# A change to a kernel

A Trainium2 kernel in raw Bass. Each change is traced through the code before it is run; then its result is given, and at the end why.

## The inputs

From the reference program:

~~~python
D_MODEL = 2048
BATCH = 1
SEQ = 256
DEPTH = 1
MLA_HEADS = 8
MLA_Q_RANK = 512
MLA_KV_RANK = 256
MLA_NOPE_DIM = 128
MLA_ROPE_DIM = 64
MLA_QK_DIM = MLA_NOPE_DIM + MLA_ROPE_DIM
MLA_V_DIM = 128
MLA_WIDTH = MLA_HEADS * MLA_V_DIM
ROPE_THETA = 10000.0
Q_BLOCK = 128
NEG_INF = -1e30
GLA_HEADS = 4
GLA_VALUE_DIM = D_MODEL // 2
GLA_KEY_DIM = GLA_VALUE_DIM // 2
GLA_HEAD_K = GLA_KEY_DIM // GLA_HEADS
GLA_HEAD_V = GLA_VALUE_DIM // GLA_HEADS
GLA_GATE_RANK = 16
GLA_GATE_TAU = 16.0
GLA_CHUNK = 64
MIX_WIDTH = MLA_WIDTH + GLA_VALUE_DIM
IN_SPLITS = (MLA_Q_RANK, MLA_KV_RANK, MLA_ROPE_DIM,
             GLA_KEY_DIM, GLA_KEY_DIM, GLA_VALUE_DIM, GLA_GATE_RANK, GLA_VALUE_DIM)
IN_COLS = sum(IN_SPLITS)
D_FF = -(-8 * D_MODEL // (3 * 256)) * 256
N_MOD = 6
RMS_EPS = 1e-6
N_MEM = 256
NSA_HEADS = 16
NSA_GROUPS = 4
NSA_HPG = NSA_HEADS // NSA_GROUPS
HEAD_DIM = 64
NSA_WIDTH = NSA_HEADS * HEAD_DIM
KV_WIDTH = NSA_GROUPS * HEAD_DIM
CMP_LEN = 32
CMP_STRIDE = 16
def setup_inputs(seed=0):
    out = dict(first_inputs(seed))
    for name, value in second_inputs(seed + 1).items():
        if name != "x":
            out[name + "_2"] = value
    return out
def setup_inputs(seed=0):
    import zlib
    import numpy as np
    out = dict(_drawn_inputs(seed))
    spreads = {}
    factors = {'g_pre_mix': 2.747,
     'g_post_mix': 4.431,
     'g_q': 8.0,
     'g_kv': 7.691,
     'g_gla': 15.135,
     'g_pre_ffn': 4.171,
     'g_post_ffn': 18.768,
     'rel_bias_2': 2.868,
     'ln_mix_pre_2': 4.563,
     'ln_mix_post_2': 4.875,
     'ln_x_pre_2': 5.249,
     'ln_x_post_2': 14.878,
     'ln_mem_2': 3.442,
     'ln_ffn_pre_2': 3.566,
     'ln_ffn_post_2': 17.056,
     'cmp_pe_2': 24.174,
     'pool_scale_2': 5.413}
    for name, (base, spread) in spreads.items():
        noise = np.random.default_rng([zlib.crc32(name.encode()), seed]).standard_normal(out[name].shape)
        drawn = base * np.exp(spread * noise) if base else spread * noise
        out[name] = __import__('jax').numpy.asarray(drawn.astype(out[name].dtype))
    for name, factor in factors.items():
        out[name] = (out[name] * factor).astype(out[name].dtype)
    return out
~~~

## The kernel

This version passes the check below. Parts that the changes do not touch are left out, as marked.

~~~python
from contextlib import ExitStack, contextmanager
import numpy as np
import concourse.bass as bass
from concourse import mybir
F32 = mybir.dt.float32
F32R = mybir.dt.float32r
I32 = mybir.dt.int32
U32 = mybir.dt.uint32
ACT = mybir.ActivationFunctionType
ALU = mybir.AluOpType
AX = mybir.AxisListType
P = 128
SEQ, D, RB = 256, 2048, 2
KT = D // P
EPS = 1e-6
NEG = -1e30
MH, QR, KVR, NOPE, ROPE, VD = 8, 512, 256, 128, 64, 128
QKD = NOPE + ROPE
HALF = ROPE // 2
GH, GK, GV, CH = 4, 128, 256, 64
GKEY, GVAL, GR = GH * GK, GH * GV, 16
NCH = SEQ // CH
Z_CQ, Z_CKV, Z_KR = 0, QR, QR + KVR
Z_QG = Z_KR + ROPE
Z_KG = Z_QG + GKEY
Z_VG = Z_KG + GKEY
Z_AG = Z_VG + GVAL
Z_RG = Z_AG + GR
ZW = Z_RG + GVAL
ZCH = [(Z_VG + 640, 400), (Z_QG, GKEY), (Z_KG, GKEY), (Z_VG, 320), (Z_VG + 320, 320), (0, 416), (416, 416), (Z_RG, 512), (Z_RG + 512, 512)]
ZN = len(ZCH)
NH, NG, HD = 16, 4, 64
HPG = NH // NG
KVW = NG * HD
CL, CS, CHID = 32, 16, 128
# ... lines 36 to 38 left out
PG, PGW = 4, 256
# ... lines 40 to 52 left out
POOL_BANK = (2, 3, 6, 7)
def unit(u):
    i, r, par = u // 4, (u % 4) // 2, u % 2
    return 8 * (i // 4) + 4 * par + i % 4, i, par, r
XH, XD = 4, 128
DFF = 5632
FN = DFF // 512
# ... lines 60 to 82 stand in the diff
MAGIC = 12582912.0
C_ID, C_TRI, C_REV, C_ONE, C_FLIP, C_MASK, C_INVF = 0, 128, 256, 384, 512, 640, 1024
C_OWN = C_INVF + HALF
# ... lines 86 to 113 left out
class Slabs:
    def __init__(self):
# ... lines 116 to 121 stand in the diff
        r, n = self.raw, self.lin
        self.i, self.i0, self.praw, self.plin = i, i0, praw, plin
        yield
        assert self.raw == r + praw and self.lin == n + plin, (self.raw - r, self.lin - n)
        self.i = None
        self.praw = self.plin = 0
        self.raw += praw * (count - 1)
        self.lin += plin * (count - 1)
    def plus(self, value, per):
        return value if self.i is None else self.i * per + (value - self.i0 * per)
    def raws(self, ahead=0):
# ... lines 133 to 141 stand in the diff
    def __init__(self, eng, sem):
        self.eng, self.sem, self.n = eng, sem, 0
    def __call__(self, ins):
        self.n += 1
        ins.then_inc(self.sem, 1)
        self.eng.wait_ge(self.sem, self.n)
TURNS = [("mem", 8, 2), ("x", 8, 1), ("cq", 2, 2), ("ckv", 1, 2), ("o", 8, 0), ("f1", 8, 1), ("z2", 8, 2),
         ("att", 4, 0), ("y", 8, 0), ("xq", 8, 2), ("xo", 2, 0), ("f2", 8, 2)]
TURN_N = {name: n for name, n, _ in TURNS}
TURN0 = {name: sum(m[1] for m in TURNS[:k]) for k, (name, _, _) in enumerate(TURNS)}
# ... lines 152 to 154 left out
LOW = {"cq", "ckv"}
GAINED = {name for name, _, kind in TURNS if kind == 1}
NORMS = ["x", "mem", "cq", "ckv", "o", "f1", "y1", "z2", "mix", "xq", "xo", "f2", "y2"]
POST = ["o", "y1", "mix", "xo", "y2"]
CHUNKS = [("xkv", 2), ("zin", ZN), ("uq", 3), ("uv", 2), ("wout", 4), ("zin2", 2 * Z2N), ("mix", 4), ("xq", 1), ("xo", 4)]
# ... lines 160 to 166 stand in the diff
def added(name, chunk=3, blocks=RB):
    return 4 * RB * POST.index(name) + RB * chunk + blocks
def build(nc, A, out):
    ctx = ExitStack()
    with ctx:
        named = {}
        def S(name):
            if name not in named:
                named[name] = ctx.enter_context(nc.semaphore(name))
            return named[name]
# ... lines 177 to 181 left out
        def at(name, shape, offset, dt=F32):
            return nc.alloc_sbuf_tensor_at(name, shape, dt, offset=offset)
        raw = sb("raw", [P, 4, 2048])
        wh = sb("wh", [P, 2, 2048], F32R)
        wl = sb("wl", [P, 2, 2048], F32R)
        X = sb("X", [P, RB, D])
# ... lines 188 to 198 left out
        CON = sb("CON", [P, CONST_W])
        vT = sb("vT", [P, P])
        bT = sb("bT", [P, P])
        modA = sb("modA", [P, 4, KT])
        cT = sb("cT", [P, KT])
# ... lines 204 to 207 left out
        mtmp = sb("mtmp", [P, KT])
# ... lines 209 to 216 left out
        Z = at("Z", [P, RB, ZW], zb)
        Z2 = at("Z2", [P, RB, Z2W], zb)
        ROWB = at("ROWB", [P, RB, D], zb)
        MEM = at("MEM", [P, RB, D], xt0)
        XS = at("XS", [P, KT, SEQ], zb + 4 * 4096)
        HROW = at("HROW", [P, RB, 512], zb + 4 * 4096)
        SIL = at("SIL", [P, RB, 512], zb + 4 * 5120)
        JUNK = at("JUNK", [P, D], zb + 4 * 8192)
        TMP = at("TMP", [P, 2, 512], zb + 4 * 10240)
# ... lines 226 to 229 left out
        ACC = at("ACC", [P, D], zb + 4 * 13408)
        ACC2 = at("ACC2", [P, D], zb + 4 * 9216)
        JUNK2 = at("JUNK2", [P, D], zb + 4 * 11264)
        wgu = at("wgu", [GR + 1, GKEY], zb + 4 * 11264)
        aT = at("aT", [GR + 1, SEQ], zb + 4 * 12288)
# ... lines 235 to 237 left out
        XN = at("XN", [P, RB, D], xt1)
# ... lines 239 to 242 left out
        PB = [ctx.enter_context(nc.psum_tensor(f"bank{b}", [P, 512], F32)) for b in range(8)]
        ident = CON[:, C_ID:C_ID + P]
        tri = CON[:, C_TRI:C_TRI + P]
        rev = CON[:, C_REV:C_REV + P]
        ones = CON[:, C_ONE:C_ONE + P]
        flip = CON[:, C_FLIP:C_FLIP + P]
        mask3 = CON[:, C_MASK:C_MASK + 3 * P]
        invf = CON[:, C_INVF:C_INVF + HALF]
        own = CON[:, C_OWN:C_OWN + 8]
        V_PRE_MIX, V_PRE_FFN, V_LN_MIX, V_LN_X, V_LN_MEM, V_LN_FFN, V_C, V_GQ, V_GKV, V_PS = (
# ... lines 253 to 259 stand in the diff
            return ap.bitcast(F32)
        la = at("la", [P, RB, GKEY], misc)
        qdT = at("qdT", [P, GH, SEQ], misc)
        kiT = at("kiT", [P, GH, SEQ], misc + 4 * 1024)
        eb = at("eb", [P, RB, GKEY], zb + 4 * 8192)
        attT = at("attT", [P, GH, RB, P], zb + 4 * 8192)
        einv = at("einv", [P, RB, GKEY], zb + 4 * 9216)
        kd = at("kd", [P, RB, GKEY], zb + 4 * 10240)
        states = at("states", [P, GH, 3, GV], misc + 4 * 2048)
        decay = sb("decay", [P, GH, NCH])
        ggla = at("ggla", [P, GV], zb + 4 * 12544)
# ... lines 271 to 320 left out
        W = {k: kview(A[k], None) for k in (
            "w_ada", "w_in", "w_uq", "w_uk", "w_uv", "w_out", "w_ffn_gate", "w_ffn_up", "w_ffn_down", "w_in_2",
            "w_br_attn_2", "w_br_pool_2", "w_mix_out_2", "w_xq_2", "w_xkv_2", "w_xo_2", "w_gate_2", "w_up_2",
            "w_down_2")}
        wpool = A["w_pool_2"].rearrange("g (t p) n -> p g t n", p=P)
        block = ctx.enter_context(nc.Block())
        slab_done, hi_made, slab_used, chunk_out = S("slab_done"), S("hi_made"), S("slab_used"), S("chunk_out")
        landed = [S(f"slab_landed{k}") for k in range(4)]
        @block.sync
        def _(sp):
            st = Slabs()
            def slab(src, parts, linear=True):
                r = st.raw
                if r >= 4:
                    sp.wait_ge(slab_done, st.raws(-3))
                n = int(np.prod(parts))
                dst = raw[:, r % 4, 0:n]
                if len(parts) == 2:
                    dst = dst.rearrange("p (t n) -> p t n", t=parts[0])
                if len(parts) == 3:
                    dst = dst.rearrange("p (g t n) -> p g t n", g=parts[0], t=parts[1])
                sp.dma_start(dst, src).then_inc(landed[r % 4], 16)
                st.next(linear)
            def ada(v, k):
                slab(W["w_ada"][:, k, v * D:(v + 1) * D], (D,), False)
            def cols(w, s, c0, width):
                slab(W[w][:, 4 * s:4 * s + 4, c0:c0 + width], (4, width))
            def load(name, dst, src, **how):
                sp.dma_start(dst, src, **how).then_inc(S(name), 16)
# ... lines 350 to 353 left out
            for name, n in (("g_pre_mix", 16), ("g_pre_ffn", 16), ("ln_mix_pre_2", 16), ("ln_x_pre_2", 16),
                            ("ln_mem_2", 16), ("ln_ffn_pre_2", 16), ("c", 16), ("g_q", 4), ("g_kv", 2),
                            ("pool_scale_2", 8)):
                load("vec_in", VROW[at_row:at_row + n, :], A[name].rearrange("(t p) -> t p", p=P))
                at_row += n
            load("vec_in", BROW[0:96, :], A["b_ada"].rearrange("(t p) -> t p", p=P))
# ... lines 360 to 387 stand in the diff
            for n in range(ZR):
                cols("w_in", z_slab(n)[1], *ZCH[z_slab(n)[0]])
                if n == ADA_SHIFT[0]:
                    bias_row(2)
                if n in ADA_SHIFT:
# ... lines 393 to 403 left out
            sp.wait_ge(S("gla_o"), GH)
# ... lines 405 to 501 left out
        def _(act):
            st = Slabs()
            def f(out_, in_, func, name, **kw):
                act.activation(out_, in_, func, **kw).then_inc(S(name), 1)
            def hi(width=2048):
                act.wait_ge(landed[st.raw % 4], st.landed())
                if st.lin >= 2:
                    act.wait_ge(slab_used, st.lins(-1))
                act.activation(wh[:, st.lin % 2, 0:width], raw[:, st.raw % 4, 0:width], ACT.Copy).then_inc(hi_made, 1)
                st.next()
            def skip(n=1):
                for _ in range(n):
                    st.next(False)
            def root_table():
                act.activation(rooted[:, :], eps[:, :], ACT.Sqrt)
            def norm_stats(name, src, n, ready=None, junk=JUNK):
                j = NORMS.index(name)
                for r in range(RB):
                    if ready is not None:
                        act.wait_ge(S("x_added"), added(ready, blocks=r + 1))
                    act.wait_ge(S("squared"), RB * j + r) if j + r else None
                    f(junk[:, 0:n], src(r), ACT.Square, "squared", accum_out=nstat[:, j, 0, r:r + 1])
                act.wait_ge(S("squared"), RB * j + RB)
                f(nstat[:, j, 1, :], nstat[:, j, 0, :], ACT.Sqrt, "rooted", scale=1.0 / n, bias=eps[:, 0:1])
# ... lines 526 to 564 left out
            def chunk_evac(c, dst, width, scale=1.0, done=None, it=None):
                act.wait_ge(slab_used, done)
                for r in range(RB):
                    act.activation(dst(r), PB[2 * (c % 2) + r][:, 0:width], ACT.Copy, scale=scale(r) if callable(scale) else scale)\
                        .then_inc(chunk_out, 1)
# ... lines 570 to 579 left out
            for b in range(TURN_N["x"]):
                g = TURN0["x"] + b
                act.wait_ge(S("turned"), g + 1)
                f(XS[:, 2 * b:2 * b + 2, :].rearrange("p t n -> p (t n)"), PB[turn_bank("x", b)][:, :], ACT.Copy, "turn_free")
            norm_stats("mem", lambda r: MEM[:, r, :], D)
# ... lines 585 to 591 stand in the diff
                                             bias=modA[:, 0, kt:kt + 1])
                    ins.then_inc(S("turn_hi"), 1)
            mem_scale = lambda r: nstat[:, NORMS.index("mem"), 2, r:r + 1]
            def z_evac(c, done):
                c0, width = ZCH[c]
                act.wait_ge(slab_used, done)
# ... lines 598 to 605 stand in the diff
                if i == 5:
                    act.wait_ge(S("rooted_inv"), NORMS.index("mem") + 1)
                    act.wait_ge(slab_used, 4)
                    for r in range(RB):
                        act.activation(TMP[:, r, :], PB[4 + r][:, :], ACT.Copy, scale=mem_scale(r)).then_inc(chunk_out, 1)
                if i == 6:
                    for b in range(2):
# ... lines 613 to 621 stand in the diff
                    h_hi(1)
                if i == 1:
                    act.wait_ge(slab_used, 8)
# ... lines 625 to 639 stand in the diff
            def gate_log():
                act.wait_ge(S("gla_f"), 4)
                for r in range(RB):
                    f(kd[:, r, :], einv[:, r, :], ACT.Ln, "log1p", bias=one[:, 0:1])
# ... lines 644 to 655 left out
            def qk_out():
                for k in range(4):
                    act.wait_ge(S("qk_turned"), k + 1)
                    dst = (qdT, kiT)[k % 2]
                    f(dst[:, 2 * (k // 2):2 * (k // 2) + 2, :].rearrange("p h n -> p (h n)"), PB[QK_BANK[k]][:, :], ACT.Copy,
                      "qk_out")
            def gla_squares(h):
                act.wait_ge(S("gla_o"), h + 1)
                for r in range(RB):
                    if h + r:
                        act.wait_ge(S("gla_sq"), RB * h + r)
                    f(JUNK2[:, 0:GV], PB[4 + h][:, GV * r:GV * r + GV], ACT.Square, "gla_sq",
                      accum_out=gst[:, 0, h, r:r + 1])
            def latent(name):
                c0, n = {"cq": (Z_CQ, QR), "ckv": (Z_CKV, KVR)}[name]
# ... lines 671 to 701 stand in the diff
            hi()
            turn_hi("cq", XTh, gain=vT[:, V_GQ:V_GQ + 4])
            z_evac(ZN - 1, st.lin - 1)
            turn_hi("ckv", XTh, 4, gain=vT[:, V_GKV:V_GKV + 2])
# ... lines 706 to 720 left out
            for c in range(2):
                act.wait_ge(S("v_made"), c + 1) if c == 0 else act.wait_ge(slab_used, st.lins())
                for r in range(RB):
                    act.activation(vrow[:, r, 512 * c:512 * c + 512], PB[2 * ((CHUNK0["uv"] + c) % 2) + r][:, :],
                                   ACT.Copy).then_inc(chunk_out, 1)
# ... lines 726 to 1019 left out
        def _(pe):
# ... lines 1021 to 1065 left out
            def slab_mm(banks, kts, width, first, last, lhs=None, row_done=None, row_free=None):
                hi_t, lo_t = lhs or (XTh, XTl)
                pe.wait_ge(slab_done, st.raws(1))
                n = len(kts)
                w = [t[:, st.lin % 2, 0:n * width].rearrange("p (t n) -> p t n", t=n) for t in (wh, wl)]
                for r in range(RB):
                    if row_free is not None:
                        pe.wait_ge(chunk_out, row_free + r + 1)
                    for q, k in enumerate(kts):
                        rows = slice(P * r, P * r + P)
                        out_ = PB[banks[r]][:, 0:width]
                        pe.matmul(out_, hi_t[:, k, rows], w[0][:, q, :], start=first and q == 0, stop=False)
                        pe.matmul(out_, hi_t[:, k, rows], w[1][:, q, :], start=False, stop=False)
                        mm = pe.matmul(out_, lo_t[:, k, rows], w[0][:, q, :], start=False, stop=last and q == n - 1)
                    if row_done and r == 0:
                        mm.then_inc(S(row_done), 1)
                mm.then_inc(slab_used, 1)
                st.next()
# ... lines 1084 to 1101 left out
            ALL = list(range(KT))
            def mod_sum(v):
                pe.wait_ge(slab_done, st.raws())
                pe.wait_ge(S("mod_ready"), v + 5)
                for k in range(KT):
                    mm = pe.matmul(PB[7][:, k:k + 1], ACC2[:, P * k:P * k + P], ones[:, 0:1], start=True, stop=True)
                mm.then_inc(S("mod_sum"), 1)
# ... lines 1109 to 1118 left out
            pe.transpose(PB[0][:, 0:126], VROW[0:126, :], ident[0:126, 0:126]).then_inc(S("vec_turned"), 1)
            pe.transpose(PB[1][:, 0:96], BROW[0:96, :], ident[0:96, 0:96]).then_inc(S("vec_turned"), 1)
            pe.wait_ge(S("rel_bias_in"), 32)
            pe.transpose(PB[2][0:BUCKETS, 0:NH], rb16[:, :], ident[0:NH, 0:NH]).then_inc(S("rel_turned"), 1)
            pe.wait_ge(S("rel_turned_out"), 1)
            pe.matmul(PB[3][0:NH, 0:SEQ], rbT[:, :], onehot[:, :], start=True, stop=True).then_inc(S("rel_made"), 1)
# ... lines 1125 to 1151 stand in the diff
                    for b in range(2):
                        for k in range(2):
                            for r in range(RB):
                                h = 2 * b + k
# ... lines 1156 to 1163 stand in the diff
                if i == 2:
                    pe.wait_ge(S("xk_out"), 2)
# ... lines 1166 to 1188 stand in the diff
                for bank, within in ((6, tri), (4, rev)):
                    for r in range(RB):
                        pe.matmul(PB[bank + r][:, :], within, la[:, r, :], start=True, stop=True).then_inc(S("cum"), 1)
# ... lines 1192 to 1198 left out
            def qk_turn():
# ... lines 1200 to 1202 left out
                for b in range(4):
                    c0 = (Z_QG, Z_KG)[b % 2]
# ... lines 1205 to 1210 left out
            def gla_scores():
                pe.wait_ge(S("qk_out"), 4)
                for b in range(2):
                    for k in range(2):
                        for r in range(RB):
                            h, rows = 2 * b + k, slice(P * r, P * r + P)
# ... lines 1217 to 1219 left out
            def state_adds(pair):
# ... lines 1221 to 1225 left out
                for m in range(6 * pair, 6 * pair + 6):
                    h, n = m // 3, m % 3
                    rows = slice(CH * (n % 2), CH * (n % 2) + CH)
# ... lines 1229 to 1233 left out
            def gla_out(h):
                pe.wait_ge(S("stated"), 3 * GH)
                pe.wait_ge(S("att_masked"), 2)
                for r in range(RB):
# ... lines 1238 to 1240 left out
                    for n in range(2 * r, 2 * r + 2):
                        if n:
                            q = CH * (n % 2)
                            mm = pe.matmul(PB[4 + h][q:q + CH, GV * r:GV * r + GV], qdT[:, h, CH * n:CH * n + CH],
                                           states[:, h, n - 1, :], start=False, stop=n % 2 == 1,
                                           skip_group_check=True)
                mm.then_inc(S("gla_o"), 1)
            for n in range(ZR):
                c, s = z_slab(n)
                if s == 0:
                    pe.wait_ge(chunk_out, RB * (CHUNK0["zin"] + c - 1))
# ... lines 1252 to 1277 stand in the diff
                    pe.wait_ge(chunk_out, RB * (CHUNK0["zin"] + 8))
# ... lines 1279 to 1284 stand in the diff
            pe.wait_ge(S("gla_done"), RB * GH)
            pe.wait_ge(slab_done, st.raws(1))
            w = [t[:, st.lin % 2, :].rearrange("p (t n) -> p t n", t=2) for t in (wh, wl)]
            for b in range(4):
                for k in range(2):
                    h = 2 * b + k
                    o = PB[4 + b][:, SEQ * k:SEQ * k + SEQ]
                    for t in range(2):
                        cols = slice(NOPE * h, NOPE * h + NOPE)
# ... lines 1294 to 1299 left out
            pe.wait_ge(slab_done, st.raws(1))
            w = [t[:, st.lin % 2, :].rearrange("p (t n) -> p t n", t=2) for t in (wh, wl)]
            for c in range(2):
                n = CHUNK0["uv"] + c
                pe.wait_ge(chunk_out, RB * (n - 1))
                for r in range(RB):
                    o, rows = PB[2 * (n % 2) + r][:, :], slice(P * r, P * r + P)
                    for t in range(2):
                        cols = slice(512 * c, 512 * c + 512)
# ... lines 1309 to 1678 left out
        def _(dve):
            st = Slabs()
            link = Chain(dve, S("dve_step"))
            def tt(out_, a, b, op):
                return dve.tensor_tensor(out_, a, b, op)
            def lo(width=2048):
                dve.wait_ge(hi_made, st.lins(1))
                tt(wl[:, st.lin % 2, 0:width], raw[:, st.raw % 4, 0:width], f32(wh[:, st.lin % 2, 0:width]),
                   ALU.subtract).then_inc(slab_done, 1)
                st.next()
# ... lines 1689 to 1711 left out
            def acc_zero():
                dve.memset(ACC[:, :], 0.0).then_inc(S("acc_zero"), 1)
# ... lines 1714 to 1816 left out
            for q, part in enumerate(TWO_PI_PARTS):
                src, dst = ((a, m), (m, a), (a, m))[q]
                link(dve.scalar_tensor_tensor(dst, t, -part, src, ALU.mult, ALU.add))
            link(dve.tensor_scalar(m[:, :, 0, :], m[:, :, 0, :], np.pi / 2, None, ALU.add))
            dve.tensor_scalar(ang[:, :, :, :], m, 3.1415925, -3.1415925, ALU.min, ALU.max).then_inc(S("angle"), 1)
            for k in range(2):
                dve.wait_ge(S("vec_turned"), k + 1)
                n = (126, 96)[k]
                dve.tensor_copy((vT, bT)[k][:, 0:n], PB[k][:, 0:n]).then_inc(S("vec_out"), 1)
            dve.wait_ge(S("rel_turned"), 1)
            dve.tensor_copy(rbT[:, :], PB[2][0:BUCKETS, 0:NH]).then_inc(S("rel_turned_out"), 1)
            dve.wait_ge(S("rel_made"), 1)
# ... lines 1829 to 1855 stand in the diff
                                                ALU.mult, ALU.add)
                    ins.then_inc(S("gained"), 1)
            def h_lo(q):
                for b in (2 * q, 2 * q + 1):
                    dve.wait_ge(S("gained"), b + 1)
                    dve.wait_ge(S("turn_hi"), HI0["x"] + b + 1)
# ... lines 1862 to 1906 stand in the diff
                for r in range(RB):
                    q = Z[:, r, Z_QG:Z_KG]
                    dve.scalar_tensor_tensor(q, q, GK ** -0.5, eb[:, r, :], ALU.mult, ALU.mult).then_inc(S("decayed"), 1)
            def k_decayed():
                for r in range(RB):
                    k = Z[:, r, Z_KG:Z_VG]
                    dve.wait_ge(S("edec_out"), r + 1)
                    tt(kd[:, r, :], k, kd[:, r, :], ALU.mult).then_inc(S("k_decayed"), 1)
                    dve.wait_ge(S("k_decayed"), r + 1)
                    tt(k, k, einv[:, r, :], ALU.mult).then_inc(S("decayed"), 1)
            def masked():
                for b in range(2):
                    dve.wait_ge(S("gla_scored"), b + 1)
                    for k in range(2):
                        for r in range(RB):
                            ins = dve.copy_predicated(attT[:, 2 * b + k, r, :], tri.bitcast(U32),
                                                      PB[6 + b][:, SEQ * k + P * r:SEQ * k + P * r + P])
                    ins.then_inc(S("att_masked"), 1)
            def state_steps(pair):
                dve.wait_ge(S("state_add"), pair + 1)
                for m in range(6 * pair, 6 * pair + 6):
# ... lines 1928 to 1932 left out
                    else:
                        dve.wait_ge(S("stated"), m)
                        dve.scalar_tensor_tensor(states[:, h, n, :], states[:, h, n - 1, :], decay[:, h, n:n + 1], src,
                                                 ALU.mult, ALU.add).then_inc(S("stated"), 1)
            def r_gained(half):
                dve.wait_ge(chunk_out, RB * (CHUNK0["zin"] + 8 + half))
                for r in range(RB):
                    c0 = Z_RG + 512 * half
                    gate = Z[:, r, c0:c0 + 512].rearrange("p (h v) -> p h v", h=2)
                    tt(gate, gate, ggla[:, :].unsqueeze(1).broadcast_to([P, 2, GV]), ALU.mult).then_inc(S("r_gained"), 1)
            for n in range(ZR):
# ... lines 1944 to 1964 stand in the diff
                    norm_inv("ckv")
                if n == ADA_SHIFT[0]:
                    dve.wait_ge(S("bias_in"), 16)
                if n in ADA_SHIFT:
# ... lines 1969 to 1979 left out
            for h in range(GH):
                for r in range(RB):
                    v, g = Z_VG + GV * h, Z_RG + GV * h
                    dve.scalar_tensor_tensor(Z[:, r, v:v + GV], PB[4 + h][:, GV * r:GV * r + GV], gst[:, 2, h, r:r + 1],
                                             Z[:, r, g:g + GV], ALU.mult, ALU.mult).then_inc(S("gla_done"), 1)
# ... lines 1985 to 2408 left out
    A = {name: nc.dram_tensor(f"in_{name}", a.shape, mybir.dt.from_np(a.dtype), kind="ExternalInput").ap()
         for name, a in host.items()}
# ... lines 2411 to 2414 left out
~~~

## The check

Each version is built for the chip and then run in the instruction-level simulator with its race detector on. The run must end, and the outputs must be finite and agree with the reference within bounds. A version can fail by a data race, a semaphore race, a deadlock, NaN or inf, wrong values, a read of memory that it has not written, or a refusal by the build. The simulator fills memory that was never written with NaN and refuses most reads of bytes that still belong to an earlier tile.

## Change 1, to the kernel above

~~~diff
--- before.py
+++ after.py
@@ -60,23 +60,23 @@
 FN_ADA = KT // 4
 ZK = 4
 ZR = 4 * (ZN - ZK) + 4
-ADA_SHIFT = (1, 2, 3) + tuple(range(5, 18))
-ADA_NEXT = {ZR - 6: 1, ZR - 5: 2, ZR - 4: 1, ZR - 3: 1, ZR - 2: 1, ZR - 1: 1}
+ADA_SHIFT = (2, 3) + tuple(range(5, 19))
+ADA_NEXT = {ZR - 5: 2, ZR - 4: 1, ZR - 3: 1, ZR - 2: 1, ZR - 1: 1}
 next_row = {n: sum(ADA_NEXT[m] for m in ADA_NEXT if m < n) for n in ADA_NEXT}
 ADA_FIRST = sum(ADA_NEXT.values())
 XKV = [(i // 4, i % 4) for i in range(8)]
-def half_steps(h):
-    name = "xz"[h]
-    steps = [("a", 0), ("a", 1)] if h == 0 else []
-    for i in range(8):
-        ahead = () if h == 0 and i == 7 else range(2 * i + 2, 2 * i + 4) if h == 0 else range(2 * i, 2 * i + 2)
-        if h and i == 7:
-            steps += [("a", k) for k in ahead] + [(name, i)]
-        else:
-            steps += [(name, i)] + [("a", k) for k in ahead]
-    return steps
+def interleaved(slabs, rows, first, each):
+    steps = [("ada", k) for k in range(first)]
+    k = first
+    for i in range(slabs - 1):
+        steps.append(("slab", i))
+        steps += [("ada", k + m) for m in range(each)]
+        k += each
+    return steps + [("ada", m) for m in range(k, rows)] + [("slab", slabs - 1)]
+STAGES = [interleaved(8, 16, 2, 2), interleaved(8, 8, 0, 1), interleaved(4, 8, 0, 2)]
+MOD_READY = (4, 4, 6, 8)
 def z_slab(n):
-    return (2 + n // 2, 2 + n % 2) if n < 4 else (3 + n // 4, n % 4)
+    return (n, 3) if n < 4 else (3 + n // 4, n % 4)
 BUCKETS, MAXD = 32, 2048
 REL_W = SEQ + P
 TWO_PI_PARTS = (6.28125, 0.0019350051879882812, 3.019916050561733e-07)
@@ -116,6 +116,7 @@
         self.raw = self.lin = 0
         self.i = None
         self.i0 = self.praw = self.plin = 0
+        self.more = [0] * 4
     @contextmanager
     def loop(self, i, count, praw, plin, i0=0):
         assert praw % 4 == 0 and plin % 2 == 0
@@ -133,9 +134,10 @@
         return self.plus(self.raw + ahead, self.praw)
     def lins(self, ahead=0):
         return self.plus(self.lin + ahead, self.plin)
-    def landed(self):
-        return self.plus(16 * (self.raw // 4 + 1), 4 * self.praw)
-    def next(self, linear=True):
+    def landed(self, transfers=1):
+        return self.plus(16 * (self.raw // 4 + self.more[self.raw % 4] + transfers), 4 * self.praw)
+    def next(self, linear=True, transfers=1):
+        self.more[self.raw % 4] += transfers - 1
         self.raw += 1
         self.lin += linear
 class Chain:
@@ -160,7 +162,7 @@
 CHUNK0 = {name: sum(n for _, n in CHUNKS[:k]) for k, (name, _) in enumerate(CHUNKS)}
 def turn_bank(name, b):
     if name in LOW:
-        return 2 + (TURN0[name] + b) % 2
+        return (TURN0[name] + b) % 2
     if name == "y":
         return (0, 1, 2, 3, 2, 3, 4, 5)[b]
     return 4 + (b % 4 if name in WIDE else (TURN0[name] + b) % 2)
@@ -253,7 +255,7 @@
             0, 16, 32, 48, 64, 80, 96, 112, 116, 118)
         mod_at = PB[1][:, 496:512]
         def z_banks(c):
-            return (2 * c, 2 * c + 1) if c < ZK else (2 * (c % 2), 2 * (c % 2) + 1)
+            return (2 * c, 2 * c + 1) if c < ZK else (2 - 2 * (c % 2), 3 - 2 * (c % 2))
         def state_at(h, n):
             return (6 + h // 2, h % 2) if n == 1 else (4 + h % 2, n // 2)
         def f32(ap):
@@ -360,28 +362,32 @@
             load("rel_bias_in", rb16[:, :], A["rel_bias_2"])
             load("rel_bias_in", onehot[:, :], A["onehot"])
             load("x_in", X[:, :, :], A["x"].rearrange("(r p) n -> p r n", p=P))
-            def ada_half(h, k):
+            def ada_half(k):
                 rows = W["w_ada"][:, k, 0:2 * D].rearrange("p (v n) -> p v n", v=2)
-                slab(rows[:, :, 1024 * h:1024 * h + 1024], (2, 1024), False)
+                slab(rows[:, :, 0:1024], (2, 1024), False)
+            def ada_quarter(q, k):
+                rows = [W["w_ada"][:, 2 * k + t, 0:2 * D].rearrange("p (v n) -> p v n", v=2)[:, :, 512 * q:512 * q + 512]
+                        for t in range(2)]
+                sp.wait_ge(slab_done, st.raws(-3))
+                for t in range(2):
+                    dst = raw[:, st.raw % 4, 1024 * t:1024 * t + 1024].rearrange("p (v n) -> p v n", v=2)
+                    sp.dma_start(dst, rows[t]).then_inc(landed[st.raw % 4], 16)
+                st.next(False, 2)
             def xkv(n):
                 c, s = XKV[n]
                 cols("w_xkv_2", s, 512 * c, 512)
-            for h in range(2):
-                for what, i in half_steps(h):
-                    if what == "a":
-                        ada_half(h, i)
-                    elif what == "x":
-                        xkv(i)
-                    else:
-                        cols("w_in", i % 2, *ZCH[i // 2])
-                    if (what, i) == ("z", 3):
-                        sp.wait_ge(S("rel_row"), 1)
-                        sp.wait_ge(S("angle"), 1)
-                        load("gla_in", wgu[0:GR, :], A["w_gate_up"])
-                        load("gla_in", wgu[GR:GR + 1, :], A["b_gate"].rearrange("(a n) -> a n", a=1))
-                        load("gla_in", ggla[:, :], A["g_gla"].partition_broadcast(P))
-            for i in range(4):
-                cols("w_in", 2 + i % 2, *ZCH[i // 2])
+            for what, i in STAGES[0]:
+                ada_half(i) if what == "ada" else xkv(i)
+            for what, i in STAGES[1]:
+                ada_quarter(2, i) if what == "ada" else cols("w_in", i % 2, *ZCH[i // 2])
+                if (what, i) == ("slab", 3):
+                    sp.wait_ge(S("rel_row"), 1)
+                    sp.wait_ge(S("angle"), 1)
+                    load("gla_in", wgu[0:GR, :], A["w_gate_up"])
+                    load("gla_in", wgu[GR:GR + 1, :], A["b_gate"].rearrange("(a n) -> a n", a=1))
+                    load("gla_in", ggla[:, :], A["g_gla"].partition_broadcast(P))
+            for what, i in STAGES[2]:
+                ada_quarter(3, i) if what == "ada" else cols("w_in", 2, *ZCH[i])
             def bias_row(v):
                 sp.wait_ge(S("acc_zero"), 1 if v == 2 else 2)
                 load("bias_in", ACC[0:1, :], A["b_ada"][v * D:(v + 1) * D].rearrange("(a n) -> a n", a=1))
@@ -585,7 +591,7 @@
             act.wait_ge(S("angle"), 1)
             f(cs[:, :, :, :], ang[:, :, :, :], ACT.Sin, "sines")
             def h_hi(q):
-                act.wait_ge(S("mod_ready"), 4 * (q // 2) + 4)
+                act.wait_ge(S("mod_ready"), MOD_READY[q])
                 for b in (2 * q, 2 * q + 1):
                     for kt in (2 * b, 2 * b + 1):
                         ins = act.activation(XTh[:, kt, :], XS[:, kt, :], ACT.Identity, scale=modA[:, 1, kt:kt + 1],
@@ -598,8 +604,8 @@
                 for r in range(RB):
                     act.activation(Z[:, r, c0:c0 + width], PB[z_banks(c)[r]][:, 0:width], ACT.Silu if c0 >= Z_RG else ACT.Copy)\
                         .then_inc(chunk_out, 1)
-            for what, i in half_steps(0)[3:]:
-                if what == "a":
+            for what, i in STAGES[0][3:]:
+                if what == "ada":
                     skip()
                     continue
                 hi()
@@ -613,9 +619,9 @@
                         act.wait_ge(S("xk_turned"), b + 1)
                         f(xkT[:, 2 * b:2 * b + 2, :].rearrange("p h n -> p (h n)"), PB[2 + b][:, :], ACT.Copy, "xk_out")
             h_hi(0)
-            for what, i in half_steps(1):
-                if what == "a":
-                    skip()
+            for what, i in STAGES[1]:
+                if what == "ada":
+                    st.next(False, 2)
                     continue
                 hi(4 * ZCH[i // 2][1])
                 if i == 0:
@@ -625,15 +631,16 @@
                     for r in range(RB):
                         act.activation(xv[:, r, :], PB[6 + r][:, :], ACT.Copy, scale=mem_scale(r)).then_inc(chunk_out, 1)
             h_hi(2)
-            for i in range(4):
-                hi(4 * ZCH[i // 2][1])
-                if i == 0:
-                    h_hi(3)
-            z_evac(0, st.lin - 2)
+            for what, i in STAGES[2]:
+                if what == "ada":
+                    st.next(False, 2)
+                else:
+                    hi(4 * ZCH[i][1])
+            h_hi(3)
             def gate_small():
                 for r in range(RB):
                     act.wait_ge(S("gate_in"), r + 1)
-                    f(eb[:, r, :], PB[2 + r][:, :], ACT.Abs, "gla_f")
+                    f(eb[:, r, :], PB[r][:, :], ACT.Abs, "gla_f")
                 act.wait_ge(S("gla_f"), 2)
                 for r in range(RB):
                     f(einv[:, r, :], eb[:, r, :], ACT.Exp, "gla_f", scale=-1.0)
@@ -671,31 +678,31 @@
                 return lambda r: Z[:, r, c0:c0 + n]
             for n in range(ZR):
                 hi(4 * ZCH[z_slab(n)[0]][1])
-                if n in (1, 3):
-                    z_evac(1 + n // 2, st.lin - 2)
-                if n % 4 == 1 and n > 4:
+                if 2 <= n < 6:
+                    z_evac(n - 2, st.lin - 2)
+                elif n % 4 == 1 and n > 6:
                     z_evac(2 + n // 4, st.lin - 2)
                 skip((n in ADA_SHIFT) + ADA_NEXT.get(n, 0))
-                if n == 3:
+                if n == 4:
                     gate_small()
-                if n == 4:
+                if n == 5:
                     gate_log()
-                if n == 6:
+                if n == 7:
                     decays()
-                if n == 7:
+                if n == 8:
                     decays_left()
-                if n == 8:
+                if n == 9:
                     decay_whole()
-                if n == 9:
+                if n == 10:
                     qk_out()
-                if n == 17:
+                if n == 18:
                     gla_squares(0)
                     gla_squares(1)
-                if n == 18:
+                    for name, width in (("cq", QR), ("ckv", KVR)):
+                        norm_stats(name, latent(name), width, junk=JUNK2[:, 512:1024])
+                if n == 19:
                     gla_squares(2)
                     gla_squares(3)
-                    for name, width in (("cq", QR), ("ckv", KVR)):
-                        norm_stats(name, latent(name), width, junk=JUNK2[:, 512:1024])
                 if n == 20:
                     for name in ("cq", "ckv"):
                         norm_rows(name, latent(name), latent(name), RB)
@@ -1125,27 +1132,37 @@
             turn("mem", lambda r, k: MEM[:, r, P * k:P * k + P], lambda: pe.wait_ge(S("mem_in"), 16))
             turned_ready("mem")
             turn("x", lambda r, k: XN[:, r, P * k:P * k + P], lambda: pe.wait_ge(S("normed"), RB))
-            def mod_parts(h):
+            def mod_half():
                 pe.wait_ge(slab_done, st.raws())
                 for v in range(2):
                     for k in range(8):
                         c0 = 1024 * v + P * k
-                        mm = pe.matmul(mod_at[:, 8 * v + k:8 * v + k + 1], (ACC, JUNK)[h][:, c0:c0 + P], ones[:, 0:1], start=h == 0,
-                                       stop=True, skip_group_check=True)
+                        mm = pe.matmul(mod_at[:, 8 * v + k:8 * v + k + 1], ACC[:, c0:c0 + P], ones[:, 0:1], start=True, stop=True,
+                                       skip_group_check=True)
                     mm.then_inc(S("mod_sum"), 2)
+            def mod_quarter(q):
+                pe.wait_ge(slab_done, st.raws())
+                for v in range(2):
+                    for k in range(4):
+                        o = mod_at[:, 8 * (q - 2) + 4 * v + k:8 * (q - 2) + 4 * v + k + 1]
+                        for par in range(2):
+                            c0 = 1024 * par + 512 * v + P * k
+                            mm = pe.matmul(o, (JUNK, ACC)[q - 2][:, c0:c0 + P], ones[:, 0:1], start=False, stop=par == 1,
+                                           skip_group_check=True)
+                    mm.then_inc(S("mod_sum"), 1)
             def xkv(n):
                 c, s = XKV[n]
                 slab_mm((4 + 2 * c, 5 + 2 * c), ALL[4 * s:4 * s + 4], 512, s == 0, s == 3, lhs=(MTh, MTl))
             pe.wait_ge(S("rel_row"), 1)
             pe.wait_ge(S("vec_out"), 2)
-            for what, i in half_steps(0):
-                if what == "a":
+            for what, i in STAGES[0]:
+                if what == "ada":
                     st.next(False)
                     continue
                 if i == 0:
                     turned_ready("x")
                 if i == 7:
-                    mod_parts(0)
+                    mod_half()
                 xkv(i)
                 if i == 5:
                     pe.wait_ge(chunk_out, RB)
@@ -1156,8 +1173,8 @@
                                 mm = pe.transpose(PB[2 + b][:, SEQ * k + P * r:SEQ * k + P * r + P],
                                                   TMP[:, r, XD * h:XD * h + XD], ident)
                         mm.then_inc(S("xk_turned"), 1)
-            for what, i in half_steps(1):
-                if what == "a":
+            for what, i in STAGES[1]:
+                if what == "ada":
                     st.next(False)
                     continue
                 c, s = i // 2, i % 2
@@ -1166,23 +1183,28 @@
                 if i == 6:
                     pe.wait_ge(chunk_out, RB * 2)
                 if i == 7:
-                    mod_parts(1)
+                    mod_quarter(2)
                 pe.wait_ge(S("x_lo"), 2 * s + 2)
                 slab_mm(z_banks(c), ALL[4 * s:4 * s + 4], ZCH[c][1], s == 0, False)
-            for i in range(4):
-                c, s = i // 2, 2 + i % 2
-                pe.wait_ge(S("x_lo"), 2 * s + 2)
-                slab_mm(z_banks(c), ALL[4 * s:4 * s + 4], ZCH[c][1], False, s == 3)
+            pe.wait_ge(S("x_lo"), 6)
+            for what, i in STAGES[2]:
+                if what == "ada":
+                    st.next(False)
+                    continue
+                if i == 3:
+                    mod_quarter(3)
+                slab_mm(z_banks(i), ALL[8:12], ZCH[i][1], False, False)
+            pe.wait_ge(S("x_lo"), 8)
             def a_turn():
-                pe.wait_ge(chunk_out, RB * 4)
-                for r in range(RB):
-                    mm = pe.transpose(PB[2][0:GR, P * r:P * r + P], Z[:, r, Z_AG:Z_RG], ident)
+                pe.wait_ge(chunk_out, RB * 3)
+                for r in range(RB):
+                    mm = pe.transpose(PB[0][0:GR, P * r:P * r + P], Z[:, r, Z_AG:Z_RG], ident)
                 mm.then_inc(S("a_turned"), 1)
             def gate():
                 pe.wait_ge(S("gla_in"), 48)
                 pe.wait_ge(S("a_out"), 2)
                 for r in range(RB):
-                    pe.matmul(PB[2 + r][:, :], aT[:, P * r:P * r + P], wgu[:, :], start=True, stop=True).then_inc(S("gate_in"), 1)
+                    pe.matmul(PB[r][:, :], aT[:, P * r:P * r + P], wgu[:, :], start=True, stop=True).then_inc(S("gate_in"), 1)
             def cumulated():
                 pe.wait_ge(S("log_a"), RB)
                 pe.wait_ge(chunk_out, RB * 6)
@@ -1252,26 +1274,26 @@
                 slab_mm(z_banks(c), ALL[4 * s:4 * s + 4], ZCH[c][1], s == 0, s == 3)
                 for _ in range((n in ADA_SHIFT) + ADA_NEXT.get(n, 0)):
                     st.next(False)
-                if n == 0:
+                if n == 1:
                     a_turn()
-                if n == 1:
+                if n == 2:
                     gate()
-                if n == 4:
+                if n == 5:
                     cumulated()
-                if n == 6:
+                if n == 7:
                     decayed_whole()
-                if n == 7:
+                if n == 8:
                     qk_turn()
-                if n == 9:
+                if n == 10:
                     gla_scores()
-                if n == 11:
+                if n == 12:
                     state_adds(0)
-                if n == 13:
+                if n == 14:
                     state_adds(1)
-                if n == 15:
+                if n == 16:
                     gla_out(0)
                     gla_out(1)
-                if n == 16:
+                if n == 17:
                     gla_out(2)
                     gla_out(3)
                 if n == 22:
@@ -1279,6 +1301,7 @@
                     turn("cq", lambda r, k: Z[:, r, Z_CQ + P * k:Z_CQ + P * k + P], lambda: pe.wait_ge(S("normed"), RB * 2))
             turn("ckv", lambda r, k: Z[:, r, Z_CKV + P * k:Z_CKV + P * k + P], lambda: pe.wait_ge(S("normed"), RB * 3))
             turned_ready("ckv")
+            pe.wait_ge(chunk_out, RB * CHUNK0["uq"])
             for c in range(3):
                 chunk(CHUNK0["uq"] + c, [0, 1, 2, 3], 512)
             st.next(False)
@@ -1829,27 +1852,40 @@
             dve.tensor_copy(relrow[:, 0:SEQ], PB[3][0:NH, 0:SEQ]).then_inc(S("rel_row"), 1)
             dve.memset(relrow[:, SEQ:REL_W], NEG).then_inc(S("rel_row"), 1)
             dve.wait_ge(S("c_gated"), 1)
-            def ada_half(h, k):
+            def ada_half(k):
                 dve.wait_ge(landed[st.raw % 4], st.landed())
                 if st.raw:
                     dve.wait_ge(slab_done, st.raws())
-                acc, w, c = (ACC, JUNK)[h], raw[:, st.raw % 4, :], cT[:, k:k + 1]
+                w, c = raw[:, st.raw % 4, :], cT[:, k:k + 1]
                 if k == 0:
-                    ins = dve.tensor_scalar(acc[:, :], w, c, None, ALU.mult)
+                    ins = dve.tensor_scalar(ACC[:, :], w, c, None, ALU.mult)
                 else:
-                    ins = dve.scalar_tensor_tensor(acc[:, :], w, c, acc[:, :], ALU.mult, ALU.add)
+                    ins = dve.scalar_tensor_tensor(ACC[:, :], w, c, ACC[:, :], ALU.mult, ALU.add)
                 ins.then_inc(slab_done, 1)
                 st.next(False)
-            def mod_half(h):
-                cols = slice(8 * h, 8 * h + 8)
-                dve.wait_ge(S("mod_sum"), 4 * h + 4)
-                tt(modA[:, 0, cols], mod_at[:, 0:8], bT[:, cols], ALU.add).then_inc(S("mod_ready"), 2)
-                link(tt(mtmp[:, cols], mod_at[:, 8:16], bT[:, KT + 8 * h:KT + 8 * h + 8], ALU.add))
-                dve.scalar_tensor_tensor(modA[:, 1, cols], mtmp[:, cols], 1.0, vT[:, V_PRE_MIX + 8 * h:V_PRE_MIX + 8 * h + 8],
-                                         ALU.add, ALU.mult).then_inc(S("mod_ready"), 2)
+            def ada_quarter(q, k):
+                dve.wait_ge(landed[st.raw % 4], st.landed(2))
+                dve.wait_ge(slab_done, st.raws())
+                for t in range(2):
+                    acc = (JUNK, ACC)[q - 2][:, 1024 * t:1024 * t + 1024]
+                    w, c = raw[:, st.raw % 4, 1024 * t:1024 * t + 1024], cT[:, 2 * k + t:2 * k + t + 1]
+                    if k == 0:
+                        ins = dve.tensor_scalar(acc, w, c, None, ALU.mult)
+                    else:
+                        ins = dve.scalar_tensor_tensor(acc, w, c, acc, ALU.mult, ALU.add)
+                ins.then_inc(slab_done, 1)
+                st.next(False, 2)
+            def mod_made(q, n, at):
+                cols = slice(4 * q, 4 * q + n)
+                inc = n // 4
+                dve.wait_ge(S("mod_sum"), MOD_READY[q])
+                tt(modA[:, 0, cols], at[:, 0:n], bT[:, cols], ALU.add).then_inc(S("mod_ready"), inc)
+                link(tt(mtmp[:, cols], at[:, n:2 * n], bT[:, KT + 4 * q:KT + 4 * q + n], ALU.add))
+                dve.scalar_tensor_tensor(modA[:, 1, cols], mtmp[:, cols], 1.0, vT[:, V_PRE_MIX + 4 * q:V_PRE_MIX + 4 * q + n],
+                                         ALU.add, ALU.mult).then_inc(S("mod_ready"), inc)
             def h_gained(q):
                 dve.wait_ge(S("turn_free"), TURN0["x"] + TURN_N["x"])
-                dve.wait_ge(S("mod_ready"), 4 * (q // 2) + 4)
+                dve.wait_ge(S("mod_ready"), MOD_READY[q])
                 for b in (2 * q, 2 * q + 1):
                     for kt in (2 * b, 2 * b + 1):
                         ins = dve.tensor_scalar(XG[:, kt, :], XS[:, kt, :], modA[:, 1, kt:kt + 1], modA[:, 0, kt:kt + 1],
@@ -1862,45 +1898,38 @@
                     part = slice(2 * b, 2 * b + 2)
                     tt(XTl[:, part, :], XG[:, part, :], f32(XTh[:, part, :]), ALU.subtract).then_inc(S("x_lo"), 1)
             turn_lo("mem", MTh, MTl, gain=vT[:, V_LN_MEM:V_LN_MEM + KT])
-            for what, i in half_steps(0):
-                if what == "a":
-                    ada_half(0, i)
-                else:
-                    lo()
-                if (what, i) == ("a", 1):
+            for what, i in STAGES[0]:
+                ada_half(i) if what == "ada" else lo()
+                if (what, i) == ("ada", 1):
                     norm_row2("x")
-                if (what, i) == ("x", 2):
+                if (what, i) == ("slab", 2):
                     norm_inv("mem")
                     dve.wait_ge(S("squared"), 2 * RB)
-            mod_half(0)
+            mod_made(0, 8, mod_at)
             h_gained(0)
             h_lo(0)
-            for what, i in half_steps(1):
-                if what == "a":
-                    ada_half(1, i)
-                else:
-                    lo(4 * ZCH[i // 2][1])
-                if (what, i) == ("z", 0):
+            for what, i in STAGES[1]:
+                ada_quarter(2, i) if what == "ada" else lo(4 * ZCH[i // 2][1])
+                if (what, i) == ("slab", 0):
                     h_gained(1)
                     h_lo(1)
-            mod_half(1)
+            mod_made(2, 4, mod_at[:, 0:8])
             h_gained(2)
             h_lo(2)
-            for i in range(4):
-                lo(4 * ZCH[i // 2][1])
-                if i == 0:
-                    h_gained(3)
-                    h_lo(3)
-                if i == 1:
-                    acc_zero()
+            for what, i in STAGES[2]:
+                ada_quarter(3, i) if what == "ada" else lo(4 * ZCH[i][1])
+            mod_made(3, 4, mod_at[:, 8:16])
+            h_gained(3)
+            h_lo(3)
+            acc_zero()
             def a_out():
                 link(dve.memset(aT[:, :], 1.0))
                 dve.wait_ge(S("a_turned"), 1)
-                dve.tensor_copy(aT[0:GR, :], PB[2][0:GR, 0:SEQ]).then_inc(S("a_out"), 2)
+                dve.tensor_copy(aT[0:GR, :], PB[0][0:GR, 0:SEQ]).then_inc(S("a_out"), 2)
             def log_a():
                 for r in range(RB):
                     dve.wait_ge(S("log1p"), r + 1)
-                    dve.scalar_tensor_tensor(la[:, r, :], PB[2 + r][:, :], 0.0, kd[:, r, :], ALU.min, ALU.subtract)\
+                    dve.scalar_tensor_tensor(la[:, r, :], PB[r][:, :], 0.0, kd[:, r, :], ALU.min, ALU.subtract)\
                         .then_inc(S("log_a"), 1)
             def q_decayed():
                 dve.wait_ge(S("einv_out"), RB)
@@ -1944,21 +1973,21 @@
                 lo(4 * ZCH[z_slab(n)[0]][1])
                 if n == ZR - 1:
                     r_gained(0)
-                if n == 2:
+                if n == 3:
                     a_out()
                 if n == 5:
                     log_a()
-                if n == 7:
+                if n == 8:
                     q_decayed()
-                if n == 8:
+                if n == 9:
                     k_decayed()
-                if n == 9:
+                if n == 10:
                     link(dve.memset(attT[:, :, :, :], 0.0))
-                if n == 11:
+                if n == 12:
                     masked()
-                if n == 13:
+                if n == 14:
                     state_steps(0)
-                if n == 15:
+                if n == 16:
                     state_steps(1)
                 if n == 20:
                     norm_inv("cq")
~~~

### Trace

1. Hunks in order.
 - Constants: ADA_SHIFT becomes (2, 3, 5..18), still 16 entries. ADA_NEXT sums to 6 instead of 7. STAGES and MOD_READY are new, and z_slab(n<4) = (n, 3).
 - Slabs: `more`, and `transfers` in `landed`/`next`.
 - turn_bank for LOW: banks 0/1. z_banks for c>=4: even c on (2,3), odd c on (0,1).
 - sync: ada_half only for columns 0:1024; ada_quarter issues two DMAs per slot.
 - ACT: MOD_READY waits, z_evac(0..3) at n=2..5, GLA steps one later, norm_stats at n=18, gate on banks 0/1.
 - PE: mod_half, mod_quarter, x_lo waits, a_turn/gate on banks 0/1, shifted steps, a new chunk_out wait before uq.
 - DVE: ada_quarter on JUNK/ACC, mod_made, late acc_zero, shifted steps.

2. Do the engines agree on slab numbers? interleaved(8,16,2,2) gives 24 raw slabs, (8,8,0,1) gives 16, (4,8,0,2) gives 12: 52 in total, 20 of them linear. The old total was 24+24+4 = 52, also 20 linear. z pieces: stage 1 does s=0,1 of chunks 0..3, stage 2 s=2, and n=0..3 s=3. Every piece is loaded once, with start at s==0 and stop at s==3.

3. Can the wait on two transfers pass early? The first quarter is raw 25, slot 1, after six single transfers. `landed(2)` = 16*(6+0+2) = 128, exactly both DMAs complete. `next(False, 2)` raises more[1] on SP, DVE and ACT, so raw 29 waits 16*(7+1+2) = 160. Both DMAs raise one semaphore, but only the full sum is awaited. PE omits the transfers, and its printed code never calls `landed`. The slot is refilled after `sp.wait_ge(slab_done, st.raws(-3))`; DVE's slab_done rides on its second half, and its queue is strict FIFO.

4. Do the quarter sums carry the right values? Slot half t holds row 2k+t as (v, 512), multiplied by `cT[:, 2 * k + t...]` into acc[1024t:]. PE reads c0 = 1024*par + 512*v + P*k and adds both par. Output column is 8(q-2)+4v+k. `mod_made(2, 4, mod_at[:, 0:8])` takes 0:4 as shift and 4:8 as scale, for kt 8..11; q=3 takes columns 8:16 for kt 12..15. Half 0 uses n=8 and columns 0:8, 8:16. All match.

5. mod_quarter has start=False on both matmuls: does stale data enter? mod_at is bank 1, columns 496:512. Chunk 0 (width 400) starts in bank 1 at stage 1, i=0, with start=True; by the PSUM page that clears written-bits over the whole 2 KiB bank. At i=7, par=0 therefore overwrites and par=1 adds. Quarter 3 uses other columns, whose bits are still clear. Chunk 0's later matmuls touch only columns below 400.

6. Bank 1 collisions of PE with DVE's mod_made: after mod_quarter(2), PE writes banks 6,7, then waits `x_lo` 6, which follows mod_made(2) on DVE. After mod_quarter(3) it again writes 6,7, then waits x_lo 8. After mod_half it waits x_lo 2. Ordered.

7. Counts: mod_sum is 2+2, 1+1, 1+1 = 4, 6, 8; mod_ready is the same. MOD_READY (4,4,6,8) fits, and the final 8 equals the old one.

8. Reuse of ACC and JUNK. Quarter 2 writes JUNK after `dve.wait_ge(S("squared"), 2 * RB)`. Quarter 3 overwrites ACC after mod_made(0) waited for PE's mod_sum 4. acc_zero comes after mod_sum 8. Accumulation across k waits slab_done = raws().

9. Can the stages deadlock? PE at stage 2, i=3 waits slab_done 51; DVE reaches it with the four quarter slabs after lo of stage 2 i=2, whose hi needs slab_used 17. ACT performs hi for i=3 (slab_used 18, PE's i=1) before h_hi(3), so DVE reaches mod_made(3). Stage 1 i=7 waits 39 in the same manner. No cycle.

10. z_evac: at n=2 lin is 23, so it waits 21, meaning n=0's slab. At n=5 chunk 3 waits 24. At n=9 `elif` gives chunk 4 at 28; n=13, 17, 21 give chunks 5, 6, 7. Z row 1 overlaps XS (floats 4096..8191): its readers h_gained(3) and h_hi(3) are finished, since PE's n=0 follows x_lo 8 and h_lo waits `turn_hi` before it raises x_lo.

11. Gate on banks 0/1: a_turn waits chunk_out 6 = two xkv chunks plus z0, both rows. It includes columns Z_AG, because ZCH[0] spans Z_VG+640..+1040. PE n=1 waits for ACT n=2, whose hi needs slab_used 21, already posted. PE n=2 waits for DVE n=3, whose hi needs 22, posted. gate overwrites bank 0 after a_out. Chunk 4 goes to banks 2,3 after chunk_out 10 (z1 included). Chunk 5 enters 0,1 at n=8, after cumulated at n=5 waited for log_a, the last gate reader. Chunks 6, 7 and 8 wait 14, 16 and 18, covering chunks 4, 5 and 6 in their banks.

12. Shifted GLA work: qk_turn at PE n=8 needs k_decayed at DVE n=9; hi(9) needs slab_used 28 (n=7). gla_out(0) at n=16 needs state_steps(1) at DVE n=16; ACT's n=18 waits follow. Relative spacing is kept. Bank choices inside decayed_whole and qk_turn are left out.

13. norm_stats at n=18 reads latents that ACT evacuated at n=13 and 17. Between lie gla_squares(0),(1), which wait on ACT's own later gla_sq completions, so those writes are finished. JUNK2[512:1024] lies clear of aT at 12288.

14. Tail: cq turns use banks 0,1 after chunk_out 20 (z7 evacuated). Chunk 8 sits in 2,3, and uq's first chunk (index 11) also takes 2,3. Would it overwrite z8? The added `pe.wait_ge(chunk_out, RB * CHUNK0["uq"])` is 22, which includes z8. ACT runs z_evac(8) before turn_hi("ckv"), so it is reached. The handling of the six ADA_NEXT rows is left out, but the names ADA_FIRST and next_row derive from the table.

15. No fault found. The riskiest new access is mod_quarter accumulating without start in bank 1, closed by chunk 0's start=True in that bank and the x_lo waits; next is uq on banks 2,3, closed by the wait for 22. The forecast is a pass, with some risk in the unseen lines.

Verdict before the run: it passes the check (chance of passing: 85 in 100).

### Result

The version passed the check. It also gave the right result on a Trainium2 chip.

## Why change 1 passed

A near version failed with a semaphore race:

~~~text
SemaphoreRace: DVE (I-11518) waits for semaphore $114 even_landed >= 16, which can be met by SP (I-220) (incremented it to 16) and also by SP (I-225) (incremented it to 32): on hardware the wait may pass after either.
~~~

From that version to this one:

~~~diff
--- before.py
+++ after.py
@@ -117,4 +117,5 @@
         self.i = None
         self.i0 = self.praw = self.plin = 0
+        self.more = [0] * 4
     @contextmanager
     def loop(self, i, count, praw, plin, i0=0):
@@ -134,7 +135,8 @@
     def lins(self, ahead=0):
         return self.plus(self.lin + ahead, self.plin)
-    def landed(self):
-        return self.plus(16 * (self.raw // 4 + 1), 4 * self.praw)
-    def next(self, linear=True):
+    def landed(self, transfers=1):
+        return self.plus(16 * (self.raw // 4 + self.more[self.raw % 4] + transfers), 4 * self.praw)
+    def next(self, linear=True, transfers=1):
+        self.more[self.raw % 4] += transfers - 1
         self.raw += 1
         self.lin += linear
@@ -368,8 +370,8 @@
                         for t in range(2)]
                 sp.wait_ge(slab_done, st.raws(-3))
-                load("even_landed", raw[:, st.raw % 4, 0:1024].rearrange("p (v n) -> p v n", v=2), rows[0])
-                dst = raw[:, st.raw % 4, 1024:2048].rearrange("p (v n) -> p v n", v=2)
-                sp.dma_start(dst, rows[1]).then_inc(landed[st.raw % 4], 16)
-                st.next(False)
+                for t in range(2):
+                    dst = raw[:, st.raw % 4, 1024 * t:1024 * t + 1024].rearrange("p (v n) -> p v n", v=2)
+                    sp.dma_start(dst, rows[t]).then_inc(landed[st.raw % 4], 16)
+                st.next(False, 2)
             def xkv(n):
                 c, s = XKV[n]
@@ -620,5 +622,5 @@
             for what, i in STAGES[1]:
                 if what == "ada":
-                    skip()
+                    st.next(False, 2)
                     continue
                 hi(4 * ZCH[i // 2][1])
@@ -632,5 +634,5 @@
             for what, i in STAGES[2]:
                 if what == "ada":
-                    skip()
+                    st.next(False, 2)
                 else:
                     hi(4 * ZCH[i][1])
@@ -1863,9 +1865,7 @@
                 st.next(False)
             def ada_quarter(q, k):
-                dve.wait_ge(S("even_landed"), 16 * (8 * (q - 2) + k + 1))
+                dve.wait_ge(landed[st.raw % 4], st.landed(2))
                 dve.wait_ge(slab_done, st.raws())
                 for t in range(2):
-                    if t:
-                        dve.wait_ge(landed[st.raw % 4], st.landed())
                     acc = (JUNK, ACC)[q - 2][:, 1024 * t:1024 * t + 1024]
                     w, c = raw[:, st.raw % 4, 1024 * t:1024 * t + 1024], cT[:, 2 * k + t:2 * k + t + 1]
@@ -1875,5 +1875,5 @@
                         ins = dve.scalar_tensor_tensor(acc, w, c, acc, ALU.mult, ALU.add)
                 ins.then_inc(slab_done, 1)
-                st.next(False)
+                st.next(False, 2)
             def mod_made(q, n, at):
                 cols = slice(4 * q, 4 * q + n)
~~~

The riskiest place is the quarter slab: two DMAs fill one slot and raise one semaphore. `dve.wait_ge(landed[st.raw % 4], st.landed(2))` asks for the full sum, 16*(6+0+2) = 128 at raw 25, which needs six earlier single transfers and both new ones. `self.more` carries the extra transfer, so raw 29 waits 160. SP starts slot 1 again only after `sp.wait_ge(slab_done, st.raws(-3))`, at raw 29 slab_done 26, which covers raw 25. No other increment can therefore meet that wait.

The near version sent every even half to one semaphore, `load("even_landed", ...)`. For raw 27 SP waited only for slab_done 24, so raw 25's even half could still be in flight. The message says so: DVE's wait for 16 can be met by SP I-220 (to 16) or I-225 (to 32); likely these are the even halves of raw 25 and raw 27. The rule comes from the message, and the DMA page of the Trainium skill agrees: two DMAs in flight on one semaphore can fill a count before the first has landed, so that page asks for one per in-flight slot. By that page the near version could read stale weights on a chip (not run).

The trace in hindsight. Step 3 decided it: 128, 160 and the refill wait recount correctly, and they cover the place where the near version broke.

Step 12 is false in "Relative spacing is kept": DVE's `log_a()` stays at `n == 5` while ACT's `gate_log()` moves from 4 to 5, and `norm_stats` stays at 18 while `gla_squares(0)` moves from 17 to 18. The order still holds, since `log_a` waits on `log1p` and hi(5) needs slab_used 24, PE's n=3.

Step 12 also rested on left-out lines for qk_turn's wait and the banks of `decayed_whole`; step 14 on the unseen handling of the ADA_NEXT rows. The pass settles those doubts for the simulator, and the correct chip result shows no harm from them there.

To carry over. When a change fills one ring slot with two DMAs, check that each wait asks for the full sum on that slot's own semaphore, that every engine using the count books the extra transfer, and that no later DMA can raise that semaphore before the wait has passed, unless it is ordered after the increments that the wait counts.
